# A change to a kernel

A Trainium2 kernel in Tile. Each change is traced through the code before it is run; then its result is given, and at the end why.

## The inputs

From the reference program:

~~~python
D_MODEL = 1024
BATCH = 1
SEQ = 1024
DEPTH = 2
MEM_LEN = 256
CHUNK = 64
NORM_EPS = 1e-6
GLA_HEADS = 4
GLA_DK = 64
GLA_DV = 96
GLA_RANK = 16
GLA_GATE_NORMALIZER = 16.0
GDN_HEADS = 4
GDN_DK = 96
GDN_DV = 96
GDN_CONV = 5
XA_HEADS = 4
XA_DH = 64
GLA_W = GLA_HEADS * GLA_DV
GDN_W = GDN_HEADS * GDN_DV
XA_W = XA_HEADS * XA_DH
MIX_W = GLA_W + GDN_W + XA_W
GDN_QKV_W = 2 * GDN_HEADS * GDN_DK + GDN_W
IN_SIZES = (
    GLA_HEADS * GLA_DK,
    GLA_HEADS * GLA_DK,
    GLA_W,
    GLA_W,
    2 * GLA_RANK,
    GDN_QKV_W,
    GDN_W,
    2 * GDN_HEADS,
    2 * GDN_HEADS,
    XA_W,
    XA_W,
)
IN_W = sum(IN_SIZES)
kernel_name = "hymba_gla_gdn_memxattn_encoder"
_drawn_inputs = setup_inputs
def setup_inputs(seed: int = 0) -> dict:
    key = jax.random.key(seed)
    ks = jax.random.split(key, 20)
    f32 = jnp.float32
    x = jax.random.normal(ks[0], (BATCH, SEQ, D_MODEL), f32)
    mem = jax.random.normal(ks[1], (BATCH, MEM_LEN, D_MODEL), f32)
    norm_w = 1.0 + 0.02 * jax.random.normal(ks[2], (DEPTH, D_MODEL), f32)
    w_in = jax.random.normal(ks[3], (DEPTH, D_MODEL, IN_W), f32) * D_MODEL ** -0.5
    gla_w2 = jax.random.normal(ks[4], (DEPTH, 2, GLA_RANK, GLA_HEADS * GLA_DK), f32) * GLA_RANK ** -0.5
    gla_b = 0.1 * jax.random.normal(ks[5], (DEPTH, 2, GLA_HEADS * GLA_DK), f32)
    gla_norm_w = 1.0 + 0.02 * jax.random.normal(ks[6], (DEPTH, GLA_DV), f32)
    gdn_conv_w = jax.random.normal(ks[7], (DEPTH, GDN_QKV_W, GDN_CONV), f32) * GDN_CONV ** -0.5
    gdn_a_log = jnp.log(jax.random.uniform(ks[8], (DEPTH, 2, GDN_HEADS), f32, 1.0, 16.0))
    dt = jnp.exp(jax.random.uniform(ks[9], (DEPTH, 2, GDN_HEADS), f32,
                                    math.log(1e-3), math.log(1e-1)))
    gdn_dt_bias = dt + jnp.log(-jnp.expm1(-dt))
    gdn_norm_w = 1.0 + 0.02 * jax.random.normal(ks[10], (DEPTH, GDN_DV), f32)
    mem_norm_w = 1.0 + 0.02 * jax.random.normal(ks[11], (DEPTH, D_MODEL), f32)
    xa_w_kv = jax.random.normal(ks[12], (DEPTH, D_MODEL, 2 * XA_W), f32) * D_MODEL ** -0.5
    xa_norm_w = 1.0 + 0.02 * jax.random.normal(ks[13], (DEPTH, XA_DH), f32)
    w_out = jax.random.normal(ks[14], (DEPTH, MIX_W, D_MODEL), f32) * MIX_W ** -0.5
    final_norm_w = 1.0 + 0.02 * jax.random.normal(ks[15], (D_MODEL,), f32)
    return {"x": x, "mem": mem, "norm_w": norm_w, "w_in": w_in, "gla_w2": gla_w2, "gla_b": gla_b,
            "gla_norm_w": gla_norm_w, "gdn_conv_w": gdn_conv_w, "gdn_a_log": gdn_a_log,
            "gdn_dt_bias": gdn_dt_bias, "gdn_norm_w": gdn_norm_w, "mem_norm_w": mem_norm_w,
            "xa_w_kv": xa_w_kv, "xa_norm_w": xa_norm_w, "w_out": w_out, "final_norm_w": final_norm_w}
def setup_inputs(seed=0):
    import zlib
    import numpy as np
    out = dict(_drawn_inputs(seed))
    spreads = {}
    factors = {'gla_b': 2.705,
     'gla_norm_w': 5.671,
     'gdn_norm_w': 6.135,
     'mem_norm_w': 5.153,
     'xa_norm_w': 7.341,
     'final_norm_w': 2.86}
    for name, (base, spread) in spreads.items():
        noise = np.random.default_rng([zlib.crc32(name.encode()), seed]).standard_normal(out[name].shape)
        drawn = base * np.exp(spread * noise) if base else spread * noise
        out[name] = __import__('jax').numpy.asarray(drawn.astype(out[name].dtype))
    for name, factor in factors.items():
        out[name] = (out[name] * factor).astype(out[name].dtype)
    return out
~~~

## The kernel

This version passes the check below. Parts that the changes do not touch are left out, as marked.

~~~python
import math
import numpy as np
import concourse.bass as bass
import concourse.tile as tile
from concourse import mybir
from concourse.masks import make_identity
F32 = mybir.dt.float32
F32R = mybir.dt.float32r
I32 = mybir.dt.int32
BF16 = mybir.dt.bfloat16
AF = mybir.ActivationFunctionType
ALU = mybir.AluOpType
AX = mybir.AxisListType
MT = bass.MemoryType
P = 128
T = 1024
D = 1024
DEPTH = 2
NT = 8
KT = 8
HEADS = 4
HD = 96
GK = 64
MEM = 256
EPS = 1e-6
IN_W = 3376
C_GQ, C_GK, C_GV, C_GZ, C_LR = 0, 256, 512, 896, 1280
C_QKV, C_DZ, C_DB, C_DA, C_XQ, C_XZ = 1312, 2464, 2848, 2856, 2864, 3120
NEG = -30000.0
FILL = 1900
LAG = 2
PRE_D = 24
INV0 = 20000
INV = 6000
CUT = 30
MIX0 = 4
DEN0 = 3
ORD = (4, 3, 5, 2, 6, 1, 7, 0)
class Kern:
    def __init__(self, tc, a, out):
        self.tc = tc
        self.nc = tc.nc
        self.a = a
        self.out = out
        self.flip = 0
    def pool(self, name, bufs=1, side=None, space=None):
        kw = dict(name=name, bufs=bufs)
        if space is not None:
            kw["space"] = space
        if space is not MT.DRAM:
            kw["reuse_waits"] = "tile"
        if side is not None:
            kw["side"] = side
        cm = self.tc.tile_pool(**kw)
        p = cm.__enter__()
        p_close = lambda: cm.__exit__(None, None, None)
        return p, p_close
    def act(self, out, in_, func=AF.Copy, **kw):
        return self.nc.scalar.activation(out, in_, func, **kw)
    def tt(self, out, a, b, op):
        return self.nc.vector.tensor_tensor(out, a, b, op=op)
    def ptt(self, out, a, b, op):
        return self.nc.gpsimd.tensor_tensor(out, a, b, op=op)
    def pin(self, i):
        self.tc.keep_in_program_order(i)
        return i
    def mat(self, *args, **kw):
        return self.pin(self.nc.tensor.matmul(*args, **kw))
    def tpose(self, *args, **kw):
        return self.pin(self.nc.tensor.transpose(*args, **kw))
    def sigmoid(self, out, x):
        self.act(out, x, AF.Exp, scale=-1.0)
        self.act(out, out, AF.Ln, bias=self.epsb(1.0, out))
        self.act(out, out, AF.Exp, scale=-1.0)
    def evac(self, out, in_):
        self.flip ^= 1
        if self.flip:
            self.act(out, in_)
        else:
            self.nc.vector.tensor_copy(out, in_)
    def rstd(self, out, ss, n, eps=EPS, mul=1.0):
        m2 = 1.0 / (mul * mul)
        self.act(out, ss, AF.Ln, scale=m2 / n, bias=self.epsb(m2 * eps, out))
        self.act(out, out, AF.Exp, scale=-0.5)
    def epsb(self, v, like):
        n = like.shape[0]
        return self.consts[round(v, 12)][0:n, :]
    def setup(self):
        nc = self.nc
        nc.scalar.preload_act_table_set("natural_log_exp_and_others")
        self.C, c0 = self.pool("C", side="left")
        C = self.C
        self.ident = C.tile([P, P], F32, name="ident")
# ... lines 94 to 96 left out
        for v in (EPS, EPS * HD, 1.0):
            key = round(v, 12)
            if key not in self.consts:
                t = C.tile([P, 1], F32, name=f"cst{len(self.consts)}")
                nc.vector.memset(t, v)
                self.consts[key] = t
        self.gB = C.tile([P, P], F32, name="gB")
        self.egc = C.tile([P, NT, 8], F32, name="egc")
        self.ekend = C.tile([P, NT, 8], F32, name="ekend")
        self.dec = C.tile([P, 2, NT, 8], F32, name="dec")
        self.nalog = C.tile([P, 8], F32, name="nalog")
        self.dtb = C.tile([P, 8], F32, name="dtb")
        self.convw = C.tile([P, 9, 5], F32, name="convw")
        self.onw = C.tile([P, KT], F32, name="onw")
        self.M = [C.tile([P, 4, NT, 64], F32, name=f"M{d}") for d in range(2)]
        self.DR, c1 = self.pool("DR", space=MT.DRAM)
        self.PS, c2 = self.pool("PS", space=MT.PSUM)
        self.closers = [c2, c1, c0]
    def psum(self, **bufs):
        p, close = self.pool("PX", space=MT.PSUM)
        self.PX, self.bufs = p, bufs
        return close
    def ps(self, tag, shape):
        tag = self.alias.get(tag, tag)
        if tag == "mm":
            return self.mm(shape)
        return self.PX.tile(shape, F32, tag=tag, name=tag, bufs=self.bufs[tag])
    def mm(self, shape=(P, 512)):
        return self.PS.tile(list(shape), F32, tag="mm", name="mm", bufs=2)
    def tr(self, shape=(P, 4, 128)):
        return self.ps("tr", list(shape))
    def split_w(self, pool, src, shape, tag, bufs):
        hi = pool.tile(shape, F32R, tag=tag + "h", name=tag + "h", bufs=bufs)
        raw = pool.tile(shape, F32, tag=tag + "l", name=tag + "r", bufs=bufs + 1)
        lo = pool.tile(shape, F32R, tag=tag + "l", name=tag + "l", bufs=bufs + 1)
        self.nc.sync.dma_start(raw, src)
        self.act(hi, raw)
        self.ptt(lo, raw, hi.bitcast(F32), ALU.subtract)
        return hi, lo
    def mm3(self, out, ah, al, bh, bl, first, last):
        mm = self.mat
        mm(out, ah, bh, start=first, stop=False)
        mm(out, ah, bl, start=False, stop=False)
        mm(out, al, bh, start=False, stop=last)
    def layer(self, l, xin, xout):
        self.sa, self.sb = ("left", "right") if l % 2 == 0 else ("right", "left")
        self.phase_norm(l, xin)
        self.phase_proj(l)
        self.phase_mix(l, xin, xout)
    def norm_rows(self, x, w_bc, out, junk, ss):
        self.act(junk, x, AF.Square, accum_out=ss)
        self.rstd(ss, ss, x.shape[-1])
        self.nc.vector.scalar_tensor_tensor(out, x, ss[:, 0:1], w_bc, op0=ALU.mult, op1=ALU.mult)
    def phase_norm(self, l, xin):
        nc = self.nc
        a = self.a
        self.Hp, self.closeH = self.pool("H", side=self.sa)
        self.W, self.closeW = self.pool("W", side=self.sa)
        N0, closeN0 = self.pool("N0", side=self.sb)
        self.Hh, self.Hl = [[None, None] for _ in range(4)], [[None, None] for _ in range(4)]
        for h in range(2):
            for k in range(4):
                self.Hh[k][h] = self.Hp.tile([P, 2, 512], F32R, name=f"Hh{k}{h}")
                self.Hl[k][h] = self.Hp.tile([P, 2, 512], F32R, name=f"Hl{k}{h}")
        self.lr_d = self.DR.tile([32, T], F32, tag="lrd", name="lr_d")
        closePX = self.psum(tr=2)
        x0 = N0.tile([P, D], F32, name="x0")
        nw = N0.tile([P, D], F32, name="nw")
        junk = N0.tile([P, D], BF16, name="junk")
        xs = {}
        def load(t):
            xs[t] = x0 if t == ORD[0] else N0.tile([P, D], F32, tag="x", name="x", bufs=3)
            nc.sync.dma_start(xs[t], xin[t])
# ... lines 170 to 174 left out
        for k in range(4):
            hi = N0.tile([P, 2, 432], F32R, name=f"w0h{k}")
            raw = N0.tile([P, 2, 432], F32, tag=f"w0l{k + 1}", name=f"w0r{k}", bufs=1)
            ks = slice(2 * k, 2 * k + 2)
            nc.sync.dma_start(raw[:, :, 48:432], win[:, ks, C_GV:C_GV + 384])
            nc.sync.dma_start(raw[:, :, 0:32], win[:, ks, C_LR:C_LR + 32])
            nc.sync.dma_start(raw[:, :, 32:48], win[:, ks, C_DB:C_DB + 16])
            w0h.append(hi)
            w0r.append(raw)
        self.ba = N0.tile([P, NT, 16], F32, name="ba")
        nc.sync.dma_start(self.convw, a["gdn_conv_w"][l].rearrange("(f p) j -> p f j", p=P))
# ... lines 186 to 190 left out
        self.vg = self.DR.tile([NT, P, 384], F32, tag="vg", name="vg")
        lr_tok = N0.tile([P, NT, 32], F32, name="lr_tok")
        def rows(t):
# ... lines 194 to 196 left out
            ss = N0.tile([P, 1], F32, tag="ss", name="ss", bufs=2)
            self.norm_rows(x, nw, x, junk, ss)
            for g in range(2):
# ... lines 200 to 203 left out
                for j in range(2):
# ... lines 205 to 207 left out
                    self.tt(self.Hl[kp][half][:, :, cs], src,
                            self.Hh[kp][half][:, :, cs].bitcast(F32), ALU.subtract)
        def first(t):
            half, tt = t // 4, t % 4
            cs = slice(tt * 128, tt * 128 + 128)
            p0 = self.mm()
            for kp in range(4):
                for j in range(2):
                    self.mm3(p0[:, 0:432], self.Hh[kp][half][:, j, cs], self.Hl[kp][half][:, j, cs],
                             w0h[kp][:, j, :], w0l[kp][:, j, :], kp + j == 0, kp == 3 and j == 1)
            nc.vector.tensor_copy(self.ba[:, t, :], p0[:, 32:48])
            nc.vector.tensor_copy(lr_tok[:, t, :], p0[:, 0:32])
            v_sb = N0.tile([P, 384], F32, tag="v_sb", name="v_sb", bufs=2)
# ... lines 221 to 224 left out
        for k in range(4):
            self.act(w0h[k], w0r[k])
            lo = N0.tile([P, 2, 432], F32R, tag=f"w0l{k}", name=f"w0l{k}", bufs=1)
            self.tt(lo, w0r[k], w0h[k].bitcast(F32), ALU.subtract)
            w0l.append(lo)
        for t in range(NT):
            if t + 2 < NT:
# ... lines 232 to 238 left out
        for g in range(2):
# ... lines 240 to 242 left out
            lr = N0.tile([32, 4, P], F32, tag="lr", name="lr", bufs=2)
# ... lines 244 to 248 left out
    def gates_a(self, N0):
# ... lines 250 to 256 left out
        def sm(name):
            return N0.tile([P, NT, 8], F32, name=name)
        e = sm("g_e")
        self.act(e, b_, AF.Exp, scale=-1.0)
# ... lines 261 to 266 left out
        self.act(y, y, AF.Exp, scale=-1.0)
# ... lines 268 to 282 left out
    def gates_b(self, N0):
        nc = self.nc
        g, beta = self.g, self.beta
        def tri(name, base, cm, pat):
            t = N0.tile([P, P], F32, name=name)
            nc.gpsimd.memset(t, 0.0)
            for h in range(2):
                s = slice(h * 64, h * 64 + 64)
                nc.gpsimd.memset(t[s, s], 1.0)
                nc.gpsimd.affine_select(
                    out=t[s, s], in_=t[s, s], pattern=[[pat, 64]],
                    compare_op=ALU.is_ge, fill=0.0, base=base, channel_multiplier=cm)
            return t
# ... lines 296 to 300 left out
        for h in range(2):
            t = N0.tile([P, P], F32, name=f"half{h}")
# ... lines 303 to 320 left out
        rows = N0.tile([64, 2, P], F32, name="rows")
        self.act(rows[:, 0, :], pt[0:64, 0, :])
        self.act(rows[:, 1, :], pt[0:64, 0, :], AF.Exp)
        self.gcr_d = self.DR.tile([NT, 8, P], F32, tag="gcr", name="gcr_d")
        self.row_d = self.DR.tile([NT, 8, P], F32, tag="rowd", name="row_d")
        nc.sync.dma_start(self.gcr_d.rearrange("t i c -> (t i) c"), rows[:, 0, :])
        nc.sync.dma_start(self.row_d.rearrange("t i c -> (t i) c"), rows[:, 1, :])
    def start_dense(self, l):
        self.qg = self.DR.tile([2, P, T], F32, tag="qg", name="qg")
        self.kg = self.DR.tile([2, P, T], F32, tag="kg", name="kg")
        self.xq = self.DR.tile([2, P, T], F32, tag="xq", name="xq")
        self.zT = self.DR.tile([8, P, T], F32, tag="zT", name="zT")
# ... lines 333 to 342 left out
        self.dense = self.dense_gen(l, items)
        self.tiles = 0
# ... lines 345 to 347 left out
        split = lambda i: self.split_w(self.W, win[:, :, items[i][0]:items[i][0] + 128], [P, KT, 128], "w", 2)
# ... lines 349 to 367 left out
    def pull(self, ns):
        while ns > 0:
            c = next(self.dense, None)
            if c is None:
                return
            ns -= c
    def upto(self, tiles):
        while self.tiles < tiles:
            next(self.dense)
    def spill(self, dst, func=AF.Copy, scale=1.0):
        st = {}
        def sink(half, ps):
            if half == 0:
                st["s"] = self.W.tile([P, T], F32, tag="sp", name="sp", bufs=1)
            s = st["s"]
            sh = s[:, half * 512:half * 512 + 512]
            if func == AF.Silu:
                self.act(sh, ps)
                g = self.W.tile([P, 512], F32, tag="sg", name="sg", bufs=1)
# ... lines 387 to 393 left out
    def conv_sink(self, f):
        nc = self.nc
        st = {}
        def sink(half, ps):
            if half == 0:
                st["pad"] = pad = self.ST.tile([P, T + 4], F32, tag="pad", name="pad", bufs=2)
                st["acc"] = self.ST.tile([P, T], F32, tag="acc", name="acc", bufs=3)
# ... lines 401 to 413 left out
    def conv_t(self, f, dst):
        acc = self.conv_out.pop(f)
        for g in range(2):
            ps = self.tr()
            for j in range(4):
                t = g * 4 + j
                self.tpose(ps[:, j, :], acc[:, t * 128:t * 128 + 128], self.ident)
            self.evac(dst[:, g * 4:g * 4 + 4, :], ps)
    def l2norm(self, ST, tok, mul):
        for g in range(4):
            v = tok[:, g * 2:g * 2 + 2, :].rearrange("p t (h d) -> p (t h) d", h=4)
            sq = ST.tile([P, T], F32, tag="acc", name="sq", bufs=3)[:, 0:8 * HD].rearrange("p (t d) -> p t d", d=HD)
            ss = ST.tile([P, 8], F32, tag="ssq", name="ssq", bufs=2)
            self.act(sq, v, AF.Square)
            self.nc.vector.tensor_reduce(ss, sq, op=ALU.add, axis=AX.X)
            self.rstd(ss, ss, 1.0, mul=mul)
            self.tt(v, v, ss.unsqueeze(2).to_broadcast([P, 8, HD]), ALU.mult)
    def back_t(self, tok, h, dst):
        nc = self.nc
        for g in range(2):
            ps = self.tr()
            for j in range(4):
                self.tpose(ps[0:HD, j, :], tok[:, g * 4 + j, h * HD:h * HD + HD], self.ident)
            self.evac(dst[:, g * 512:g * 512 + 512].rearrange("p (a b) -> p a b", a=4), ps[0:HD])
    def phase_proj(self, l):
# ... lines 439 to 441 left out
        ST = self.ST
        KTp, closeKT = self.pool("KT", side=self.sb)
        closePX = self.psum(tr=2, cp=2, kv=2)
        N = self.decays(GC)
        self.kv_d = self.DR.tile([2, NT, P, 384], F32, tag="kvd", name="kv_d")
        self.qd_d = self.DR.tile([2, HD, 4, T], F32, tag="qdd", name="qd_d")
        kT = [KTp.tile([HD, T], F32, name=f"kT{h}") for h in range(4)]
        qT = KTp.tile([HD, 4, T], F32, name="qT")
        tok = lambda: ST.tile([P, NT, 384], F32, tag="tok", name="tok", bufs=1)
        def v_out(i):
            v = ST.tile([P, NT, P], F32, tag="v_t", name="v_t", bufs=1)
            self.conv_t(6 + i, v)
            nc.sync.dma_start(self.kv_d[1, :, :, i * 128:i * 128 + 128].rearrange("t p c -> p t c"), v)
        U = 1290
# ... lines 456 to 482 left out
        for h in range(4):
            self.back_t(q_tok, h, qT[:, h, :])
            for d in range(2):
                row = ST.tile([P, T], F32, tag="acc", name="row", bufs=3)[0:HD]
                nc.sync.dma_start(row.rearrange("p (t c) -> p t c", t=NT),
                                  self.row_d[:, d * 4 + h].unsqueeze(0).to_broadcast([HD, NT, P]))
                self.ptt(row, row, qT[:, h, :], ALU.mult)
                nc.sync.dma_start(self.qd_d[d, :, h], row)
            self.pull(U)
        for _ in self.phase_a(N, kT, qT, KTp):
            self.pull(U)
        closeKT()
        self.closeST()
        SX, self.closeSX = self.pool("SX", side=self.sb)
        for g in self.invert(l, N, SX):
            self.pull(g)
        closePX()
    def decays(self, GC):
        nc = self.nc
        cap = GC.tile([P, 2, 64], F32, name="cap")
# ... lines 503 to 509 left out
        N = GC.tile([P, 4, NT, 2, 64], F32, name="N")
        gsrc = self.gcr_d.rearrange("t (d h) (f c) -> h f (t d) c", d=2, f=2)
        for h in range(4):
# ... lines 513 to 518 left out
            bshape = [P, NT, 2, 64]
            self.ptt(r, r, gcs.unsqueeze(3).to_broadcast(bshape), ALU.subtract)
            self.tt(r, r, cap.unsqueeze(1).to_broadcast(bshape), ALU.min)
            self.act(r, r, AF.Exp)
            self.ptt(r, r, bts.unsqueeze(3).to_broadcast(bshape), ALU.mult)
        return N
    def phase_a(self, N, kT, qT, SA):
        nc = self.nc
        qkd = self.DR.tile([4, P, NT, 2, 64], F32, tag="qkd", name="qkd")
        self.qkd = qkd
        for h in range(4):
            qk = SA.tile([P, NT, 2, 64], F32, tag="qk", name="qk", bufs=2)
            for g in range(2):
# ... lines 532 to 541 left out
                e = N[:, h, ts]
                self.tt(qk[:, ts], ps[:, :, 1, :].unsqueeze(2).to_broadcast(sh), e, ALU.mult)
                self.tt(e, ps[:, :, 0, :].unsqueeze(2).to_broadcast(sh), e, ALU.mult)
                yield
            nc.sync.dma_start(qkd[h], qk)
    def invert(self, l, N, SX):
        nc = self.nc
        U = SX.tile([P, 2, 32, 32], F32, name="U")
        kv = self.mem_kv(l, SX)
        next(kv)
        Nv = N.rearrange("p h t d (e c) -> p d e (h t) c", e=2)
        turn = lambda v, d: v.rearrange("p s c -> p c s") if d == 0 else v
# ... lines 554 to 557 left out
        X = SX.tile([P, 2, 32, 32], F32, name="X")
# ... lines 559 to 562 left out
        X2 = SX.tile([P, 2, 32, n2], F32, name="X2")
# ... lines 564 to 566 left out
        for j in range(31, 0, -1):
            c0 = max(j - CUT, 0)
            w = n2 - c0
            tmp = SX.tile([P, 2, 32, n2], F32, tag="tmp2", name="tmp2", bufs=1)
            tv = tmp[:, :, 0:j, 0:w]
            sh = [P, 2, j, w]
            self.ptt(tv, U[:, :, 0:j, j:j + 1].to_broadcast(sh), X2[:, :, j:j + 1, c0:].to_broadcast(sh), ALU.mult)
            self.ptt(X2[:, :, 0:j, c0:], X2[:, :, 0:j, c0:], tv, ALU.subtract)
        for j in range(CUT - 1, 0, -1):
            w = CUT - j
            tmp = SX.tile([P, 2, 256], F32, tag="tmp", name="tmp", bufs=1)
            tv = tmp[:, :, 0:j * w].rearrange("p b (s c) -> p b s c", s=j)
            sh = [P, 2, j, w]
            self.tt(tv, U[:, :, 0:j, j:j + 1].to_broadcast(sh), X[:, :, j:j + 1, j:CUT].to_broadcast(sh), ALU.mult)
            self.tt(X[:, :, 0:j, j:CUT], X[:, :, 0:j, j:CUT], tv, ALU.subtract)
        self.act(X[:, :, :, CUT:], X2)
        FT = [SX.tile([P, 4, NT, 32], F32, name=f"FT{d}") for d in range(2)]
        fl = lambda v: v.rearrange("p h t c -> p (h t) c")
        for d in range(2):
            M = self.M[d]
# ... lines 587 to 596 left out
        for g in range(2):
# ... lines 598 to 609 left out
            Y = SX.tile([P, 4, 4, 32], F32, tag="Y", name="Y", bufs=2)
# ... lines 611 to 621 left out
            for d in range(2):
                for f in range(2):
                    rf = f * 64 + d * 32
                    oc = slice((1 - d) * 32, (1 - d) * 32 + 32)
                    self.act(self.M[d][rf:rf + 32, :, g * 4:g * 4 + 4, oc], pz[rf:rf + 32], scale=-1.0)
            yield 1290
    def phase_mix(self, l, xin, xout):
        self.closeSX()
        self.closeGC()
        OA, closeOA = self.pool("OA", side=self.sb)
        MP, closeMP = self.pool("MP", side=self.sb)
        GP, closeGP = self.pool("GP", side=self.sb)
        closePX = self.psum(cp=2, R=1, pt=1, x=2)
        self.alias = {"ga": "x", "gb": "x", "tr": "x", "gx": "x"}
        self.oacc = [OA.tile([P, 384], F32, name=f"oa{t}") for t in range(NT)]
# ... lines 637 to 641 left out
        for _ in self.chain(MP):
            self.block += 1
            for t in range(NT):
                if t not in self.ready_at and self.tails[0] > 2 * t + 1 and self.tails[1] > 2 * (NT - 1 - t) + 1:
                    self.ready_at[t] = self.block + LAG
            ns += FILL
            while ns > 0:
                c = next(fill, 0)
                if not c:
                    ns = 0
                ns -= c
# ... lines 653 to 656 left out
        for _ in fill:
# ... lines 658 to 664 left out
    def filler(self, l, xin, xout, GP, closeGP):
        pre = self.gla_pre(l, GP)
        done = 0
        for i in range(24):
            next(pre, None)
            yield 500
            if i == 1:
                for _ in range(DEN0):
                    next(self.dense, None)
                    yield 1290
            while done < (i + 1) * PRE_D // 24 and next(self.dense, None) is not None:
                done += 1
                yield 1290
        for _ in pre:
            yield 500
        closeGP()
        self.open_mix()
        mixer = self.mixes()
        gated = 0
        for _ in range(MIX0):
            next(self.dense, None)
            yield 1290
        left = (23 - self.tiles) * 8 - 2
        done = 0
        for i in range(24):
            next(mixer)
            yield 700
            while done < (i + 1) * left // 24 and next(self.dense, None) is not None:
                done += 1
                yield 1290
        for c in self.dense:
            yield c
        self.closeW()
        self.closeH()
        self.open_out(l)
        ready = lambda i: (i < NT and self.mixed > i and
                           self.block >= self.ready_at.get(ORD[i], 1 << 30))
        can_mix = lambda: self.mixed < min(gated + 3, NT)
        for i in range(NT + 1):
            g = None
            if i:
                t = ORD[i - 1]
                if i < NT:
                    x = self.OB.tile([P, D], F32, tag="xr", name="xr", bufs=1)
                else:
                    x = self.OX.tile([P, D], F32, tag="big", name="xr", bufs=2)
                self.nc.sync.dma_start(x, xin[t])
                for u, _ in enumerate(self.out_tile(self.OB, t, x, xout)):
                    yield 1290
                    if can_mix():
                        next(mixer, None)
                        yield 700
                    if g is None and ready(i):
                        g = self.gate_tile(self.OG, ORD[i])
                        next(g)
                    elif g and u in (4, 6):
                        next(g)
                        yield 400
            while i < NT and g is None:
                if ready(i):
                    g = self.gate_tile(self.OG, ORD[i])
                    next(g)
                    for _ in range(2):
                        if can_mix():
                            next(mixer, None)
                        yield FILL
                elif can_mix():
                    next(mixer, None)
                    yield 700
                else:
                    yield 0
            if g:
                for _ in g:
                    yield 400
                    if can_mix():
                        next(mixer, None)
                        yield 700
                gated += 1
        for _ in mixer:
            pass
    def open_mix(self):
        self.OX, self.closeOX = self.pool("OX", side=self.sb)
        self.xa_setup(self.OX)
        self.gla_setup(self.OX)
        self.om, self.loaded = {}, {}
        self.mixed = 0
        self.mix_load(ORD[0])
    def open_out(self, l):
        nc = self.nc
        self.OG, self.closeOG = self.pool("OG", side=self.sb)
        self.OB, self.closeOB = self.pool("OB", side=self.sa)
        nc.sync.dma_start(self.onw, self.a["o_norm_w"][l])
        fw = self.OB.tile([P, D], F32, name="fw")
        self.load_wout(l, self.OB)
        self.fw = None
        if l == DEPTH - 1:
            self.fw = fw
            nc.sync.dma_start(fw, self.a["final_norm_w"].to_broadcast([P, D]))
    def mix_load(self, t):
        self.loaded[t] = self.xa_load(self.OX, t), self.gla_load(self.OX, t)
    def mixes(self):
        for i, t in enumerate(ORD):
            o = self.om[t] = self.OX.tile([P, 640], F32, tag="o", name="o", bufs=3)
            xl, gl = self.loaded.pop(t)
            x = self.xa_tile(self.OX, xl, o[:, 384:640])
            g = self.gla_tile(self.OX, gl, o[:, 0:384])
            for j, u in enumerate((x, g, x, g, x, x, g, x)):
                next(u, None)
                if j == 6 and i + 1 < NT:
                    self.mix_load(ORD[i + 1])
                if j == 7:
                    self.mixed = i + 1
                yield
    def prep_load(self, MP, d, t):
        kv = MP.tile([P, 2, 384], F32, tag="kv", name="kv", bufs=2)
        self.nc.sync.dma_start(kv, self.kv_d[:, t].rearrange("k p c -> p k c"))
        return kv
    def prep(self, MP, d, t, kv):
        nc = self.nc
        ds = slice(d * 4, d * 4 + 4)
        M = self.M[d]
        qk = MP.tile([P, 4, 64], F32, tag="qk", name="qkt", bufs=4)
# ... lines 787 to 790 left out
        ke = MP.tile([P, 4, HD], F32, tag="ke", name="ke", bufs=2)
        self.ptt(ke, kt, b4(self.egc[:, t, ds]), ALU.mult)
        kend = MP.tile([P, 4, HD], F32, tag="kend", name="kend", bufs=4)
        self.ptt(kend, kt, b4(self.ekend[:, t, ds]), ALU.mult)
        self.nMb ^= 1
        Mb = self.Mb[self.nMb]
        for f in range(2):
            r = slice(f * 64, f * 64 + 64)
            self.act(Mb[r, :, r], M[r, :, t, :])
        return dict(kend=kend, qk=qk, ke=ke, vt=vt, Mb=Mb)
    def prep_units(self, MP, d, t, p):
        nc = self.nc
        ke, vt, Mb = p["ke"], p["vt"], p["Mb"]
        u = MP.tile([P, 4, HD], F32, tag="u", name="u", bufs=3)
        wq = MP.tile([HD, 4, 2, P], F32, tag="wq", name="wq", bufs=3)
        nc.sync.dma_start(wq.rearrange("p h f c -> p h (f c)")[:, :, 64:192], self.qd_d[d, :, :, t * 128:t * 128 + 128])
        p.update(u=u, wq=wq)
        def units():
            pu = self.ps("pt", [P, 4, HD])
            for h in range(4):
                self.mat(pu[:, h, :], Mb[:, h, :], vt[:, h, :], start=True, stop=True)
            self.evac(u, pu)
            yield
            pw = self.ps("pt", [HD, 4, P])
            for h in range(4):
                self.mat(pw[:, h, :], ke[:, h, :], Mb[:, h, :], start=True, stop=True)
            self.evac(wq.rearrange("p h f (a c) -> p h (f a) c", a=2)[:, :, 0:4:3, :],
                      pw.rearrange("p h (f c) -> p h f c", f=2))
            yield
        return units()
    def chain(self, MP):
        S = [None, None]
        self.nMb = 0
        self.Mb = [MP.tile([P, 4, P], F32, name=f"Mb{i}") for i in range(2)]
# ... lines 825 to 833 left out
        tile_of = lambda d, i: i if d == 0 else NT - 1 - i
        def ahead():
            if order:
                d, i = order.pop(0)
                loads[(d, i)] = self.prep_load(MP, d, tile_of(d, i))
        def scale(d, i):
            if i < NT:
                preps[(d, i)] = self.prep(MP, d, tile_of(d, i), loads.pop((d, i)))
        def load(d, i):
            if i < NT:
                units.append(self.prep_units(MP, d, tile_of(d, i), preps[(d, i)]))
        def unit():
            while units:
                if next(units[0], 1) is None:
                    return
                units.pop(0)
        st = [{}, {}]
        def head(d, n):
# ... lines 852 to 857 left out
            if S[d] is not None:
# ... lines 859 to 861 left out
                vn = MP.tile([P, 4, HD], F32, tag=f"vn{d}", name="vn", bufs=1)
                self.tt(vn[r], pp["u"][r], cp[r], ALU.subtract)
                vnr = vn[r]
                if n < 2 * NT - 1:
                    dS = MP.tile([HD, 4, HD], F32, tag=f"S{d}", name=f"S{d}", bufs=2)
                    dec = self.dec[0:HD, f, t, d * 4:d * 4 + 4]
                    self.ptt(dS, S[d], dec.unsqueeze(2).to_broadcast([HD, 4, HD]), ALU.mult)
                    st[d]["dS"] = dS
            st[d].update(cp=cp, vnr=vnr, first=S[d] is None)
        def tail(d, n):
            pp = preps[(d, n // 2)]
# ... lines 873 to 877 left out
            if n < 2 * NT - 1:
                R = self.ps("R", [P, 4, HD])
                for h in range(4):
                    self.mat(R[0:HD, h, :], pp["kend"][r, h, :], vnr[:, h, :], start=True, stop=True)
                if first:
                    Sn = MP.tile([HD, 4, HD], F32, tag=f"S{d}", name=f"S{d}", bufs=2)
# ... lines 884 to 888 left out
            for h in range(4):
                self.mat(cp[ro, h, :], pp["qk"][r, h, :], vnr[:, h, :],
                         start=first and h == 0, stop=h == 3, skip_group_check=True)
            oa = self.oacc[t][r]
            if (t, f) not in arrived:
                arrived.add((t, f))
                self.act(oa.rearrange("p (h d) -> p h d", h=4), cp[ro])
            else:
                og = MP.tile([P, 4, HD], F32, tag="og", name="og", bufs=1)
# ... lines 898 to 900 left out
        N2 = 2 * NT
        ahead(), ahead()
        scale(0, 0)
        load(0, 0)
        yield
        while units:
            unit()
            yield
        ahead()
        for n in range(N2 + 2):
            if n % 2 == 0:
                scale(1, n // 2), scale(0, n // 2 + 1)
            if n < N2:
                head(0, n)
# ... lines 915 to 924 left out
            if 0 < n <= N2:
                head(1, n - 1)
                while units:
                    unit()
                if n % 2:
                    ahead(), ahead()
                yield
            if n % 2 == 0:
                load(1, n // 2), load(0, n // 2 + 1)
    def gla_pre(self, l, G):
        nc = self.nc
        a = self.a
        one = G.tile([P, 512], F32, name="one")
        nc.gpsimd.memset(one, 1.0)
        nc.gpsimd.memset(one[:, 0:512:128], 0.0)
        lrT = G.tile([32, T], F32, name="lrT")
        nc.sync.dma_start(lrT, self.lr_d)
        w2 = G.tile([32, 2, 256], F32, name="w2")
# ... lines 943 to 945 left out
        gb = G.tile([P, 2, 2], F32, name="gb")
        nc.sync.dma_start(gb, a["gla_b"][l].rearrange("d (q p) -> p d q", p=P))
        self.ge_d = self.DR.tile([4, 2, P, T], F32, tag="ged", name="ge_d")
        self.s_d = self.DR.tile([NT, 4, P, HD], F32, tag="sd", name="s_d")
        groups = [(pr, d, hf) for pr in range(2) for d in range(2) for hf in ((0, 1), (1, 0))[d]]
        st = {}
        def gate(pr, d, hf):
            fresh = hf == d
            if fresh:
                st["pm", pr, d] = G.tile([P, NT], F32, tag="pm", name="pm", bufs=2)
                st["pl", pr, d] = G.tile([P, NT], F32, tag="pl", name="pl", bufs=2)
                st["f", pr, d] = G.tile([P, NT], F32, tag="ff", name="ff", bufs=2)
            pm, pl, f = (st[x, pr, d] for x in ("pm", "pl", "f"))
            cs = slice(hf * 512, hf * 512 + 512)
            qk = G.tile([P, 2, 512], F32, tag="qkin", name="qkin", bufs=1)
# ... lines 961 to 965 left out
            m = G.tile([P, 512], F32, tag="gm", name="gm", bufs=1)
            nc.vector.tensor_scalar(m, ps, bias, 0.0, op0=ALU.add, op1=ALU.min)
            e = G.tile([P, 512], F32, tag="ge", name="ge", bufs=1)
# ... lines 969 to 972 left out
            pc = G.tile([P, 512], F32, tag="gp", name="gp", bufs=1)
# ... lines 974 to 987 left out
            qe = G.tile([P, 2, 512], F32, tag="qe", name="qe", bufs=3)
# ... lines 989 to 996 left out
            else:
                f0, f1 = ((1, 5), (5, 8))[hf]
                self.tt(f[:, f0:f1], pl[:, f0:f1], pm[:, f0 - 1:f1 - 1], ALU.add)
            self.act(f[:, f0:f1], f[:, f0:f1], AF.Exp, scale=1.0 / 16)
            st["qe"] = st.get("qe", []) + [qe]
        def state(pr, d, hf):
            qe = st["qe"].pop(0)
            f = st["f", pr, d]
            U = st.pop("U", None) if hf != d else None
            v = G.tile([P, 4, 2, HD], F32, tag="gv", name="gv", bufs=1)
# ... lines 1007 to 1013 left out
            kt = G.tile([P, 4, P], F32, tag="kt", name="kt", bufs=1)
            self.evac(kt, kp)
            yield
            R = self.ps("gx", [P, 4, HD])
# ... lines 1018 to 1022 left out
            sb = G.tile([P, 4, HD], F32, tag="sb", name="sb", bufs=1)
            for t in order:
                j = t % 4
                if U is not None:
                    tp = t - 1 if d == 0 else t + 1
                    nc.vector.tensor_scalar(sb[:, j, :], U, f[:, tp:tp + 1], None, op0=ALU.mult)
                else:
                    nc.gpsimd.memset(sb[:, j, :], 0.0)
                Un = G.tile([P, HD], F32, tag="U", name="U", bufs=2)
                if U is None:
                    nc.vector.tensor_copy(Un, R[:, j, :])
                else:
                    self.tt(Un, R[:, j, :], sb[:, j, :], ALU.add)
                U = Un
# ... lines 1037 to 1051 left out
    def gla_setup(self, G):
        nc = self.nc
        self.mask = []
        for nm, cm, pat in (("mF", -1, 1), ("mB", 1, -1)):
            m = G.tile([P, P], F32, name=nm)
            nc.gpsimd.memset(m, 1.0)
            nc.gpsimd.affine_select(out=m, in_=m, pattern=[[pat, P]], compare_op=ALU.is_ge, fill=0.0,
                                    base=0, channel_multiplier=cm)
            self.mask.append(m.bitcast(I32))
        self.Ab = [G.tile([P, 4, P], F32, name=f"A{d}") for d in range(2)]
        for d in range(2):
            nc.gpsimd.memset(self.Ab[d], 0.0)
    def gla_load(self, G, t):
        nc = self.nc
        qk = G.tile([P, 4, 2, P], F32, tag="gqk", name="gqk", bufs=1)
        nc.sync.dma_start(qk.rearrange("p h e c -> p (h e) c"),
                          self.ge_d[:, :, :, t * 128:t * 128 + 128].rearrange("h e p c -> p (h e) c"))
        vt = G.tile([P, 4, HD], F32, tag="gv", name="gv", bufs=1)
        nc.sync.dma_start(vt.rearrange("p h d -> p (h d)"), self.vg[t])
        S = G.tile([P, 4, HD], F32, tag="gS", name="gS", bufs=1)
        nc.sync.dma_start(S, self.s_d[t].rearrange("h p c -> p h c"))
        return qk, vt, S
    def gla_tile(self, G, loaded, o):
        qk, vt, S = loaded
# ... lines 1076 to 1082 left out
        A = G.tile([P, 4, P], F32, tag="As", name="As", bufs=1)
# ... lines 1084 to 1090 left out
    def mem_kv(self, l, XP):
        nc = self.nc
        a = self.a
        mT = XP.tile([P, KT, MEM], F32, name="mT")
        mw = XP.tile([P, D], F32, name="mw")
        return self.mem_units(l, XP, mT, mw)
    def mem_units(self, l, XP, mT, mw):
        nc = self.nc
# ... lines 1099 to 1102 left out
        for m in range(2):
            x = XP.tile([P, D], F32, tag="mx", name="mx", bufs=2)
            nc.sync.dma_start(x, a["mem"][0, m * 128:m * 128 + 128, :])
            junk = XP.tile([P, D], BF16, tag="junk", name="mj", bufs=1)
            ss = XP.tile([P, 1], F32, tag="ss", name="mss", bufs=2)
            self.act(junk, x, AF.Square, accum_out=ss)
            self.rstd(ss, ss, D)
            self.act(x, x, scale=ss[:, 0:1])
            self.ptt(x, x, mw, ALU.mult)
            xs.append(x)
        yield 0
# ... lines 1114 to 1121 left out
        self.mkv = self.DR.tile([P, 4, MEM], F32, tag="mkv", name="mkv")
        kv = XP.tile([P, 4, MEM], F32, tag="mx", name="kv", bufs=2)
        for e in range(2):
            ps = [self.ps("kv", [P, MEM]) for _ in range(2)]
            for c in range(2):
                w = XP.tile([P, 4, 256], F32, tag="wkv", name="wkv", bufs=2)
                nc.sync.dma_start(w, wkv[:, 4 * c:4 * c + 4, e * 256:e * 256 + 256])
                for j in range(4):
                    k = 4 * c + j
                    for i in range(2):
                        if e == 0:
                            x, y = w[:, j, i * 128:i * 128 + 128], mT[:, k, :]
                        else:
                            x, y = mT[:, k, i * 128:i * 128 + 128], w[:, j, :]
                        self.mat(ps[i], x, y, start=k == 0, stop=k == KT - 1)
                yield 1290
            for i in range(2):
                self.act(kv[:, e * 2 + i, :], ps[i])
        nc.sync.dma_start(self.mkv, kv)
    def xa_setup(self, XP):
        mkv = XP.tile([P, 4, MEM], F32, name="mkv")
        self.nc.sync.dma_start(mkv, self.mkv)
        self.mkT, self.mv = mkv[:, 0:2, :], mkv[:, 2:4, :]
    def xa_load(self, XP, t):
        xq = XP.tile([P, 2, P], F32, tag="xq", name="xq", bufs=1)
        self.nc.sync.dma_start(xq, self.xq[:, :, t * 128:t * 128 + 128].rearrange("q p c -> p q c"))
        return xq
    def xa_tile(self, XP, xq, o):
        nc = self.nc
        mkT, mv = self.mkT, self.mv
        sc = 64 ** -0.5
        pe = XP.tile([P, 4, MEM], F32, tag="big", name="pe", bufs=2)
        sm = XP.tile([P, 4], F32, tag="xsm", name="xsm", bufs=2)
        mx = XP.tile([P, 4], F32, tag="xmx", name="xmx", bufs=2)
        for hh in range(2):
# ... lines 1157 to 1161 left out
            nc.vector.tensor_reduce(mx[:, hs], psc, op=ALU.max, axis=AX.X)
            nc.vector.tensor_scalar(mx[:, hs], mx[:, hs], -sc, None, op0=ALU.mult)
            for pr in range(2):
                i = hh * 2 + pr
                self.act(pe[:, i, :], psc[:, pr, :], AF.Exp, scale=sc, bias=mx[:, i:i + 1],
                         accum_out=sm[:, i:i + 1])
            yield
        nc.vector.reciprocal(sm, sm)
        pT = XP.tile([P, 4, 2, P], F32, tag="big", name="pT", bufs=2)
# ... lines 1171 to 1183 left out
        self.tt(o.rearrange("p (q h d) -> p h q d", q=2, h=2),
                po.rearrange("p (h q) d -> p h q d", h=2),
                sm.rearrange("p (h q) -> p h q", h=2).unsqueeze(3).to_broadcast([P, 2, 2, 64]), ALU.mult)
        yield
    def load_wout(self, l, pool):
        nc = self.nc
        wo = self.a["w_out"][l].rearrange("(k p) c -> p k c", p=P)
        self.wo = [[None] * KT for _ in range(2)]
        LAG_W = 6
        raws = []
        def raw(i):
            if i + LAG_W < 2 * KT:
                return pool.tile([P, 512], F32, tag=f"wol{i + LAG_W}", name=f"wor{i}", bufs=1)
            j = i + LAG_W - 2 * KT
            if j % 2 == 0:
                tag, n, where = (("xr", 1, pool), ("oh", 2, self.OG), ("ol", 2, self.OG))[j // 2]
                raws.append(where.tile([P, D], F32, tag=tag, name=f"wor{i}", bufs=n))
            return raws[-1][:, j % 2 * 512:j % 2 * 512 + 512]
        for c in range(2):
            for k in range(KT):
                i = c * KT + k
                hi = pool.tile([P, 512], F32R, name=f"woh{c}{k}")
                r = raw(i)
                lo = pool.tile([P, 512], F32R, tag=f"wol{i}", name=f"wol{i}", bufs=1)
                nc.sync.dma_start(r, wo[:, k, c * 512:c * 512 + 512])
                self.act(hi, r, scale=self.onw[:, k:k + 1])
                nc.vector.scalar_tensor_tensor(lo, r, self.onw[:, k:k + 1], hi.bitcast(F32),
                                               op0=ALU.mult, op1=ALU.subtract)
                self.wo[c][k] = (hi, lo)
    def gate_tile(self, OX, t):
        nc = self.nc
        om, oa = self.om.pop(t), self.oacc[t]
        z = OX.tile([P, KT, P], F32, tag="z", name="z", bufs=1)
        nc.sync.dma_start(z, self.zT[:, :, t * 128:t * 128 + 128].rearrange("k p c -> p k c"))
        sq = self.OX.tile([P, D], F32, tag="big", name="osq", bufs=2)
        ss = OX.tile([P, 12], F32, tag="oss", name="oss", bufs=2)
        self.act(sq[:, 0:640], om, AF.Square)
        self.act(sq[:, 640:1024], oa, AF.Square)
        h4 = lambda v: v.rearrange("p (h d) -> p h d", h=4)
        groups = ((om[:, 0:384], sq[:, 0:384], ss[:, 0:4]), (oa, sq[:, 640:1024], ss[:, 8:12]),
                  (om[:, 384:640], sq[:, 384:640], ss[:, 4:8]))
        for _, q, s in groups:
            nc.vector.tensor_reduce(s, h4(q), op=ALU.add, axis=AX.X)
        nc.vector.tensor_scalar(ss[:, 4:8], ss[:, 4:8], HD / 64.0, None, op0=ALU.mult)
        self.rstd(ss, ss, HD)
        for v, _, s in groups:
            self.tt(h4(v), h4(v), s.unsqueeze(2).to_broadcast([P, 4, v.shape[1] // 4]), ALU.mult)
        cols = [v[:, c:c + 128] for v, _, _ in groups for c in range(0, v.shape[1], 128)]
        yield
        oh = OX.tile([P, KT, P], F32R, tag="oh", name="oh", bufs=2)
        ol = OX.tile([P, KT, P], F32R, tag="ol", name="ol", bufs=2)
        self.oT = getattr(self, "oT", {})
        self.oT[t] = (oh, ol)
        for g in range(2):
            gs = slice(g * 4, g * 4 + 4)
            ps = self.tr()
            for j in range(4):
                k = g * 4 + j
                self.tpose(ps[:, j, :], cols[k], self.ident)
            self.tt(z[:, gs, :], ps, z[:, gs, :], ALU.mult)
            self.act(oh[:, gs, :], z[:, gs, :])
            self.ptt(ol[:, gs, :], z[:, gs, :], oh[:, gs, :].bitcast(F32), ALU.subtract)
            yield
    def out_tile(self, OX, t, x, xout):
        nc = self.nc
        oh, ol = self.oT.pop(t)
        for c in range(2):
            cs = slice(c * 512, c * 512 + 512)
            ps = self.mm()
            for k in range(KT):
                wh, wl = self.wo[c][k]
                self.mm3(ps, oh[:, k, :], ol[:, k, :], wh, wl, k == 0, k == KT - 1)
                if k % 2 and k < KT - 1:
                    yield
            self.tt(x[:, cs], ps, x[:, cs], ALU.add)
            yield
        if self.fw is not None:
            junk = self.OX.tile([P, D], F32, tag="big", name="ojunk", bufs=2)
            fs = OX.tile([P, 1], F32, tag="ofs", name="ofs", bufs=2)
            self.norm_rows(x, self.fw, x, junk, fs)
        (nc.gpsimd if t == ORD[-1] else nc.scalar).dma_start(xout[t], x)
def build(tc, a, out):
# ... lines 1266 to 1269 left out
    for l in range(DEPTH):
        if l == DEPTH - 1:
            dst = xo
        else:
            dst = k.DR.tile([NT, P, D], F32, name=f"xres{l}")
# ... lines 1275 to 1278 left out
_INS = ["x", "mem", "norm_w", "w_in", "gla_w2", "gla_b", "gdn_conv_w", "gdn_a_log", "gdn_dt_bias",
        "mem_norm_w", "xa_w_kv", "w_out", "final_norm_w"]
def kernel(**inputs):
# ... lines 1282 to 1287 left out
    onw = _np.concatenate([_np.tile(inputs["gla_norm_w"], (1, 4)), _np.tile(inputs["gdn_norm_w"], (1, 4)),
                           _np.tile(inputs["xa_norm_w"], (1, 4))], axis=1)
    ins["o_norm_w"] = _np.ascontiguousarray(onw.reshape(DEPTH, KT, P).transpose(0, 2, 1))
    ins["final_norm_w"] = ins["final_norm_w"].reshape(1, D)
    nc = _bacc.Bacc("TRN2", target_bir_lowering=False, num_devices=1)
    arrays, aps = {}, {}
    for name, arr in ins.items():
        arrays[f"in_{name}_dram"] = arr
        aps[name] = nc.dram_tensor(f"in_{name}_dram", arr.shape, _mybir.dt.from_np(arr.dtype),
                                   kind="ExternalInput").ap()
    out = nc.dram_tensor("out_0_dram", (1, T, D), _mybir.dt.float32, kind="ExternalOutput").ap()
    with _tile.TileContext(nc, schedule_with_timeline_sim=True) as tc:
        build(tc, aps, out)
    r = _run(nc, [arrays], core_ids=[0])
    return r.results[0]["out_0_dram"]
~~~

## The check

Each version is built for the chip and then run in the instruction-level simulator with its race detector on. The run must end, and the outputs must be finite and agree with the reference within bounds. A version can fail by a data race, a semaphore race, a deadlock, NaN or inf, wrong values, a read of memory that it has not written, or a refusal by the build. The simulator fills memory that was never written with NaN and refuses most reads of bytes that still belong to an earlier tile. Tile gives a tile its slot at its first write; tiles of one tag take their slots in the order in which the code first writes them, while other ready work may be reordered; a deadlock over slots is found when the kernel is built. The race detector takes semaphore waits and drains, with what follows from them, as order. Queue order serves between TensorE's matmuls and transposes, except in the row-tile case below; on another engine it does not order a compute instruction's write after an earlier compute instruction's read, whatever the distance. It also counts as data races, when nothing orders them, two engines on one PSUM bank and 32-partition quadrant, reads included; two matmuls from different row tiles of one tiling mode into one bank and quadrant; and two Pool instructions in which different Q7 cores both read or both write the same 16 partitions, the cores being counted from each operand's start partition. A wait on an engine's compute instruction covers its earlier compute instructions. Most reads of SBUF or PSUM bytes last written under another tensor's name are refused, padding included.

## Change 1, to the kernel above

~~~diff
--- before.py
+++ after.py
@@ -27,13 +27,16 @@
 C_GQ, C_GK, C_GV, C_GZ, C_LR = 0, 256, 512, 896, 1280
 C_QKV, C_DZ, C_DB, C_DA, C_XQ, C_XZ = 1312, 2464, 2848, 2856, 2864, 3120
 NEG = -30000.0
-FILL = 1900
+FILL = 1500
 LAG = 2
 PRE_D = 24
 INV0 = 20000
 INV = 6000
 CUT = 30
-MIX0 = 4
+MIX0 = 5
+MIXN = 16
+GAP0 = 0
+WPM = 1
 DEN0 = 3
 ORD = (4, 3, 5, 2, 6, 1, 7, 0)
 class Kern:
@@ -686,17 +689,24 @@
             yield 1290
         left = (23 - self.tiles) * 8 - 2
         done = 0
-        for i in range(24):
+        for i in range(MIXN):
             next(mixer)
             yield 700
-            while done < (i + 1) * left // 24 and next(self.dense, None) is not None:
+            while done < (i + 1) * left // MIXN and next(self.dense, None) is not None:
                 done += 1
                 yield 1290
         for c in self.dense:
             yield c
         self.closeW()
         self.closeH()
-        self.open_out(l)
+        wout = self.open_out(l)
+        for _ in range(24 - MIXN):
+            for _ in range(WPM):
+                next(wout, None)
+            next(mixer)
+            yield 700
+        while self.wo[0][KT - 1] is None:
+            next(wout)
         ready = lambda i: (i < NT and self.mixed > i and
                            self.block >= self.ready_at.get(ORD[i], 1 << 30))
         can_mix = lambda: self.mixed < min(gated + 3, NT)
@@ -709,7 +719,11 @@
                 else:
                     x = self.OX.tile([P, D], F32, tag="big", name="xr", bufs=2)
                 self.nc.sync.dma_start(x, xin[t])
+                for _ in range(2):
+                    next(wout, None)
                 for u, _ in enumerate(self.out_tile(self.OB, t, x, xout)):
+                    for _ in range(2):
+                        next(wout, None)
                     yield 1290
                     if can_mix():
                         next(mixer, None)
@@ -740,6 +754,10 @@
                         next(mixer, None)
                         yield 700
                 gated += 1
+                if i == 0:
+                    for _ in range(GAP0):
+                        next(mixer, None)
+                        yield 700
         for _ in mixer:
             pass
     def open_mix(self):
@@ -755,11 +773,11 @@
         self.OB, self.closeOB = self.pool("OB", side=self.sa)
         nc.sync.dma_start(self.onw, self.a["o_norm_w"][l])
         fw = self.OB.tile([P, D], F32, name="fw")
-        self.load_wout(l, self.OB)
         self.fw = None
         if l == DEPTH - 1:
             self.fw = fw
             nc.sync.dma_start(fw, self.a["final_norm_w"].to_broadcast([P, D]))
+        return self.load_wout(l, self.OB)
     def mix_load(self, t):
         self.loaded[t] = self.xa_load(self.OX, t), self.gla_load(self.OX, t)
     def mixes(self):
@@ -1199,17 +1217,30 @@
                 tag, n, where = (("xr", 1, pool), ("oh", 2, self.OG), ("ol", 2, self.OG))[j // 2]
                 raws.append(where.tile([P, D], F32, tag=tag, name=f"wor{i}", bufs=n))
             return raws[-1][:, j % 2 * 512:j % 2 * 512 + 512]
-        for c in range(2):
-            for k in range(KT):
-                i = c * KT + k
-                hi = pool.tile([P, 512], F32R, name=f"woh{c}{k}")
-                r = raw(i)
-                lo = pool.tile([P, 512], F32R, tag=f"wol{i}", name=f"wol{i}", bufs=1)
-                nc.sync.dma_start(r, wo[:, k, c * 512:c * 512 + 512])
-                self.act(hi, r, scale=self.onw[:, k:k + 1])
-                nc.vector.scalar_tensor_tensor(lo, r, self.onw[:, k:k + 1], hi.bitcast(F32),
-                                               op0=ALU.mult, op1=ALU.subtract)
-                self.wo[c][k] = (hi, lo)
+        tiles = [raw(i) for i in range(2 * KT)]
+        def fetch(i):
+            c, k = divmod(i, KT)
+            nc.sync.dma_start(tiles[i], wo[:, k, c * 512:c * 512 + 512])
+        def split(i):
+            c, k = divmod(i, KT)
+            r = tiles[i]
+            hi = pool.tile([P, 512], F32R, name=f"woh{c}{k}")
+            lo = pool.tile([P, 512], F32R, tag=f"wol{i}", name=f"wol{i}", bufs=1)
+            self.act(hi, r, scale=self.onw[:, k:k + 1])
+            nc.vector.scalar_tensor_tensor(lo, r, self.onw[:, k:k + 1], hi.bitcast(F32),
+                                           op0=ALU.mult, op1=ALU.subtract)
+            self.wo[c][k] = (hi, lo)
+        ahead = 2
+        for i in range(KT + ahead):
+            fetch(i)
+            if i >= ahead:
+                split(i - ahead)
+            yield
+        for i in range(KT + ahead, 2 * KT):
+            fetch(i)
+        for i in range(KT, 2 * KT):
+            split(i)
+            yield
     def gate_tile(self, OX, t):
         nc = self.nc
         om, oa = self.om.pop(t), self.oacc[t]
~~~

### Trace

1. The diff, hunk by hunk.
- Constants: `FILL` 1900 to 1500, `MIX0` 4 to 5, new `MIXN = 16`, `GAP0 = 0`, `WPM = 1`. Pacing only.
- `filler`, first part: 16 mixer steps before `closeW`/`closeH`; 8 more after `open_out`, each with one `next(wout, None)`; a `while` until `self.wo[0][7]` is set.
- `filler`, output loop: two `next(wout, None)` after `dma_start(x, xin[t])` and two per `out_tile` yield. Touches tags `xr`, `oh`, `ol`.
- `GAP0` loop: zero trips.
- `open_out`: returns `load_wout` as a generator, after the `fw` DMA.
- `load_wout`: raw tiles made up front; `fetch` and `split` separated. Tags `wol0`..`wol15` (bufs 1), `xr` (1), `oh` (2), `ol` (2).

2. Where the raw tiles live. `raw(i)` with `i + 6 < 16` gives tag `wol{i+6}`: i = 0..9 use `wol6`..`wol15`. For i = 10..15, j = 0..5: halves 10 and 11 share one [128, 1024] tile of tag `xr` in OB; 12 and 13 share one of tag `oh` in OG; 14 and 15 share one of tag `ol` in OG. `lo` of split i uses `wol{i}`.

3. The first loop of `load_wout`, by `next` call. Call 1 sets `self.wo` to None, makes the tiles and runs fetch(0). Call 2: fetch(1). Call 3: fetch(2), split(0). Call 8: fetch(7), split(5). The 8 trips of `range(24 - MIXN)` end here. The `while` makes call 9 (fetch 8, split 6) and call 10 (fetch 9, split 7), and `self.wo[0][7]` is then set. The reset in call 1 also guards layer 1 against the stale list of layer 0.

4. Do the `wol` slots cycle in this loop? split(6) writes `lo` into `wol6`, held by raw 0, whose readers are split(0) of call 3. split(7) takes `wol7` from raw 1, released by split(1). Each raw i in 0..9 is the first written tile of its tag, and its readers precede the `lo` that follows it. This part is free of cycles.

5. Mixer count. 16 + 8 = 24 steps, eight per tile, so `self.mixed` is 3 at the output loop as before. Tag `o` has 3 slots and three tiles are live. The mixer uses pool OX, not W or H, so running it after `closeW` touches no closed pool in the printed lines; parts of `xa_tile` and `gla_tile` are left out. The remainder of `self.dense` is drained by `for c in self.dense`.

6. Trip i = 0 of the output loop. `if i:` is false, so `wout` is not advanced. `gate_tile(ORD[0])` writes `oh` and `ol` for tile 4. Each takes the first of its two slots, since raws 12 to 15 have not been written and hold no slot yet.

7. Trip i = 1. `i < NT`, so `x = self.OB.tile([P, D], F32, tag="xr", name="xr", bufs=1)`, then `self.nc.sync.dma_start(x, xin[t])`. This is the first write to any tile of tag `xr` in this layer's OB, so `x` takes the only slot. Only after it comes `for _ in range(2): next(wout, None)`. Call 11 leaves the first loop and runs `for i in range(KT + ahead, 2 * KT): fetch(i)`, that is fetch(10)..fetch(15), then split(8). Call 12 runs split(9).

8. Which tile of tag `xr` is written first? In the passing kernel the raw tile for halves 10 and 11 was written and consumed inside `open_out`, before any `x`. Now fetch(10) writes that tile after the DMA into `x`. The tile() call for the raw came earlier, but the slot goes with the first write, and tiles of one tag are first written in code order. So `x` holds the slot, and fetch(10) has to wait for the release of `x`.

9. When is `x` released? Its accessors in `out_tile` are `self.tt(x[:, cs], ps, x[:, cs], ALU.add)` for c = 0 and c = 1, the norm in the last layer, and `dma_start(xout[t], x)`. The c = 1 add reads `ps`, which accumulates `self.mm3(ps, oh[:, k, :], ol[:, k, :], wh, wl, ...)` with `wh, wl = self.wo[1][k]`. `self.wo[1][2]` comes from split(10): `self.act(hi, r, scale=self.onw[:, k:k + 1])` with `r = tiles[10]`, which fetch(10) writes.

10. Is the chain of step 9 cut earlier by a None in `self.wo`? `out_tile` yields at k = 1, 3, 5 and after the add, four times for c = 0. After u = 0 come split(10), split(11); after u = 1 split(12), split(13); after u = 2 split(14), split(15). The generator is spent before c = 1 starts at u = 4, so every entry is set and tracing completes without a Python error.

11. The cycle. fetch(10) needs the `xr` slot. The slot is freed when `x` of tile 4 is stored. The store needs the c = 1 add, the add needs the k = 2 matmuls of c = 1, these need split(10), and split(10) needs fetch(10). All edges but the first are data dependencies, so no reordering of ready work removes them, and `bufs=1` leaves no second slot. It closes in layer 0 already.

12. Remaining places. Tag `oh`: tile 4's `oh` holds slot one, the raw for 12 and 13 takes slot two, and the next gate's `oh` waits for split(13); that alone would resolve. Tag `ol` behaves the same with 14 and 15. split(8)..split(15) take `wol8`..`wol15` from raws 2..9, all read by call 10. Engines and operands of `act` and `scalar_tensor_tensor` are unchanged. Each raw half is written by fetch under the name split reads. Space does not grow: same tags, same sizes. `fw` is now written before the weights, in a tile of its own. `FILL` shifts only how much filler runs per chain block; the `yield 0` path is unchanged and `ready` still gates `gate_tile`.

13. Weighing. The only fault found is the slot cycle on tag `xr`, certain on every schedule, since it follows from write order and data flow. A deadlock over slots is found when the kernel is built, ahead of any simulated race or wrong value. The forecast is a deadlock reported at build time, with fetch(10) waiting on the residual tile `x`.

Verdict before the run: it deadlocks (chance of passing: 4 in 100).

### Result

The version deadlocked.

~~~text
DeadlockException: Deadlock detected!
Tile wor10_4797 (needed by I-5059, InstDMACopy from kernel.py::1223) is waiting for a slot of tag 'xr' of pool 'OB' (bufs=1); all of that tag's slots are held by xr_5057.
Tile gqk_5362 (needed by I-5363, InstDMACopy from kernel.py::1085) is waiting for a slot of tag 'gqk' (without tag= or offset=, a tile's tag is its name) of pool 'OX' (bufs=1); all of that tag's slots are held by gqk_4942.
Tile gv_5364 (needed by I-5365, InstDMACopy from kernel.py::1088) is waiting for a slot of tag 'gv' (without tag= or offset=, a tile's tag is its name) of pool 'OX' (bufs=1); all of that tag's slots are held by gv_4944.
Tile gS_5366 (needed by I-5367, InstDMACopy from kernel.py::1090) is waiting for a slot of tag 'gS' (without tag= or offset=, a tile's tag is its name) of pool 'OX' (bufs=1); all of that tag's slots are held by gS_4946.
Tile z_5465 (needed by I-5466, InstDMACopy from kernel.py::1248) is waiting for a slot of tag 'z' (without tag= or offset=, a tile's tag is its name) of pool 'OG' (bufs=1); all of that tag's slots are held by z_5129.
Tile xq_5604 (needed by I-5605, InstDMACopy from kernel.py::1165) is waiting for a slot of tag 'xq' (without tag= or offset=, a tile's tag is its name) of pool 'OX' (bufs=1); all of that tag's slots are held by xq_5360.
If the tiles on a line above must be live at the same time, raise bufs= for their tag or give some of them another tag.
  line 1330, in kernel: with _tile.TileContext(nc, schedule_with_timeline_sim=True) as tc:
~~~

## Trying a fix

Steps 7 to 11 found it: `wor10_4797`, written by fetch(10), waits for the one `xr` slot of `OB`, held by `xr_5057`, the residual `x`. A repair must write and read halves 10 and 11 before `x` is loaded; `oh` and `ol` have two slots.

~~~diff
--- before.py
+++ after.py
@@ -719,7 +719,7 @@
                 else:
                     x = self.OX.tile([P, D], F32, tag="big", name="xr", bufs=2)
+                for _ in range(4):
+                    next(wout, None)
                 self.nc.sync.dma_start(x, xin[t])
-                for _ in range(2):
-                    next(wout, None)
                 for u, _ in enumerate(self.out_tile(self.OB, t, x, xout)):
                     for _ in range(2):
~~~

Calls 11 to 14 now fetch halves 10 to 15 and split 8 to 11 before `x` is first written, so `x` waits only for splits that need no residual. Splits 12 to 15 follow the next two yields, before c = 1. Tags and space are unchanged. The other waiting tiles look like consequences of the stalled matmuls; a fault hidden by the early mixer steps remains the main risk, and a modest one. Chance of passing: 85 in 100.

The patched version passed the check.

The run confirms that writing halves 10 and 11 before `x` removes the slot cycle, and that the early mixer steps hid no second fault that the check reports; the patched version was not run on a chip. The patch cures the fault. "Must" is too strict: writing halves 10 and 11 before `x` already gives their tile the slot, so their splits need not come first in the code, and a second slot or another tag, as the message offers, would also cut the cycle. None of these was run alone.

## Why change 1 failed

Rule, from Tile's slot allocation and borne out by both runs: a tile gets its slot at its first write, and a later tile of a one-slot tag waits until the holder is released. In the original kernel the same raw tile borrowed `xr`, but `open_out` fetched and split all 16 pieces before any `x`.

On a chip. The build stops while the instructions are being ordered, so no program exists and nothing reaches a chip.

The trace in hindsight. Steps 7 to 11 decided it, by the right cause.

Step 1 is false in "Pacing only": `WPM` and `MIXN`, with the `while`, set how many times `load_wout` is advanced before the output loop, and so whether fetch(10) is written before or after `x`.

Step 12 is false in "raws 2..9, all read by call 10": call 10 reaches split(7); in the failing version raws 8 and 9 are read in calls 11 and 12. That still precedes split(14) and split(15), so no cycle follows.

Step 5 rested on left-out lines of `xa_tile` and `gla_tile`; the patched version, with the same `MIXN = 16`, settles that for the check.

To carry over. When an eager load becomes a generator advanced piecemeal and its staging tiles borrow another tile's tag, count the `next` calls to find which tile of that tag is now written first. Where all slots of the tag are held, with `bufs=1` as soon as one tile is, check that the release of at least one holder does not depend on data staged through the tile that waits.
